# A change to a kernel

A Trainium2 kernel in raw Bass. Each change is traced through the code before it is run; then its result is given, and at the end why.

## The inputs

From the reference program:

~~~python
D_MODEL = 1024
BATCH = 1
SEQ = 512
DEPTH = 2
DEC_BATCH = 8
DEC_SEQ = 8
PAST_LEN = 512
PAGE_SIZE = 128
HEAD_DIM = 64
ML_HEADS = 4
RW_HEADS = 4
NSA_HEADS = 8
NSA_KV_HEADS = 2
NSA_GROUP = NSA_HEADS // NSA_KV_HEADS
ML_WIDTH = ML_HEADS * HEAD_DIM
RW_WIDTH = RW_HEADS * HEAD_DIM
NSA_WIDTH = NSA_HEADS * HEAD_DIM
KV_WIDTH = NSA_KV_HEADS * HEAD_DIM
MIX_WIDTH = ML_WIDTH + RW_WIDTH + NSA_WIDTH
ML_CHUNK = 64
ML_CONV = 4
ML_NORM_EPS = 1e-6
RW_LORA_W = 64
RW_LORA_A = 64
RW_LORA_G = 128
RW_GN_EPS = 64e-5
CMP_LEN = 32
CMP_STRIDE = 16
CMP_HID = 128
SEL_BLOCK = 64
SEL_TOPN = 8
WINDOW = 512
Q_BLOCK = 64
ROPE_THETA = 10000.0
D_FF = 2816
N_EXPERTS = 8
TOP_K = 2
D_EXP = 1408
RMS_EPS = 1e-6
NEG = -1e30
SEL_NEG = -1e9
FORCE_BONUS = 1e3
ML_COLS = 4 * ML_WIDTH + 2 * ML_HEADS
RW_COLS = 3 * RW_WIDTH + RW_LORA_W + RW_LORA_A + RW_LORA_G
NSA_COLS = NSA_WIDTH + 6 * KV_WIDTH + 3 * NSA_HEADS
N_IN = ML_COLS + RW_COLS + NSA_COLS
~~~

The reference program's inputs, by name, type and shape:

~~~text
x_prompt: float32 [1, 512, 1024]
x_sample: float32 [8, 8, 1024]
cache_nsa_kv: float32 [2, 40, 128, 4, 2, 64]
cache_win_kv: float32 [2, 8, 512, 2, 2, 64]
state_mlstm_C: float32 [2, 8, 4, 64, 64]
state_mlstm_n: float32 [2, 8, 4, 64]
state_mlstm_m: float32 [2, 8, 4]
state_mlstm_conv: float32 [2, 8, 3, 512]
state_rwkv_S: float32 [2, 8, 4, 64, 64]
state_rwkv_shift: float32 [2, 8, 1024]
page_table: int32 [8, 4]
norm_mix_w: float32 [2, 1024]
w_in: float32 [2, 1024, 3360]
ml_conv_w: float32 [2, 4, 512]
ml_conv_b: float32 [2, 512]
ml_b_i: float32 [2, 4]
ml_b_f: float32 [2, 4]
ml_norm_w: float32 [2, 256]
rw_mu: float32 [2, 1024]
rw_w0: float32 [2, 256]
rw_w2: float32 [2, 64, 256]
rw_a0: float32 [2, 256]
rw_a2: float32 [2, 64, 256]
rw_g2: float32 [2, 128, 256]
rw_k_k: float32 [2, 256]
rw_k_a: float32 [2, 256]
rw_r_k: float32 [2, 4, 64]
rw_ln_w: float32 [2, 256]
rw_ln_b: float32 [2, 256]
nsa_cmp_pos: float32 [2, 2, 32, 64]
nsa_cmp_w1: float32 [2, 2, 2048, 128]
nsa_cmp_w2: float32 [2, 2, 128, 64]
w_out: float32 [2, 1024, 1024]
norm_ffn_w: float32 [2, 1024]
ffn_w1: float32 [1, 1024, 2816]
ffn_w3: float32 [1, 1024, 2816]
ffn_w2: float32 [1, 2816, 1024]
moe_router: float32 [1, 1024, 8]
moe_w1: float32 [1, 8, 1024, 1408]
moe_w3: float32 [1, 8, 1024, 1408]
moe_w2: float32 [1, 8, 1408, 1024]
norm_final_w: float32 [1024]
~~~

## The kernel

This version passes the check below. Parts that the changes do not touch are left out, as marked.

~~~python
from contextlib import ExitStack
import numpy as np
import concourse.bass as bass
from concourse import mybir
F32 = mybir.dt.float32
F32R = mybir.dt.float32r
I32 = mybir.dt.int32
BF16 = mybir.dt.bfloat16
ALU = mybir.AluOpType
ACT = mybir.ActivationFunctionType
AX = mybir.AxisListType
P = 128
D = 1024
KD = D // P
SEQ = 512
# ... lines 16 to 21 left out
TILES = [(i * P, P) for i in range(PT)] + [(SEQ, NS_TOK)]
# ... lines 23 to 25 left out
HD = 64
CMP = 31
# ... lines 28 to 37 left out
RING = 11
# ... lines 39 to 44 left out
CNQ, CCK, CCV, CSK, CSV, CWK, CWV, CGATE = 16, 20, 21, 22, 23, 24, 25, 26
# ... lines 46 to 125 left out
def table_layout():
    at, col = {}, 0
    for k, v in tables().items():
        at[k] = (col, v.shape[0], v.shape[1])
# ... lines 130 to 146 left out
        self.buf, self.at, self.end = buf, start, end
    def take(self, *dims):
        n = int(np.prod(dims))
        assert self.at + n <= self.end, (self.at, n, self.end)
        v = self.buf[:, self.at:self.at + n]
        self.at += n
        if len(dims) == 2:
            v = v.rearrange("p (a b) -> p a b", b=dims[1])
        elif len(dims) == 3:
            v = v.rearrange("p (a b c) -> p a b c", b=dims[1], c=dims[2])
        elif len(dims) == 4:
            v = v.rearrange("p (a b c d) -> p a b c d", b=dims[1], c=dims[2], d=dims[3])
        return v
def build(nc, A):
    with ExitStack() as ctx:
# ... lines 162 to 172 left out
        def S(name):
            if name not in sems:
                part = name.startswith(FIRST)
                if name.startswith("moe_") and FFN_ONLY:
                    sems[name] = S(FFN_ONLY.pop())
                    return sems[name]
                if part or name.startswith(SECOND):
                    if used[part] == len(shared):
                        shared.append(ctx.enter_context(nc.semaphore(f"part_{len(shared)}")))
                    sems[name] = shared[used[part]]
                    used[part] += 1
                else:
                    sems[name] = ctx.enter_context(nc.semaphore(name))
            return sems[name]
# ... lines 187 to 195 left out
        def put_at(name, n_, at, dt=F32, rows=P):
            return nc.alloc_sbuf_tensor_at(name, [rows, n_], dt, offset=4 * at)
# ... lines 198 to 206 left out
        ident_h = put_at("ident_h", P, half_at, BF16)
        tri_h = put_at("tri_h", P, half_at + 64, BF16)
        head_h = put_at("head_h", 16, half_at + 128, BF16)
        stat_h = put_at("stat_h", 4 * 48, half_at + 136, BF16)
# ... lines 211 to 220 left out
        ps_buf = ctx.enter_context(nc.psum_tensor("ps_buf", [P, 8, 512], F32))
# ... lines 222 to 241 left out
        def tb(name, rows=None, lo=0):
            c, r, w = TAB[name]
            return tab[lo:(rows or r), c:c + w]
        ident = tb("ident")
        x = x_buf[:, :].rearrange("p (k t) -> p k t", t=T)
        hmix = n_buf[:, :].rearrange("p (k t) -> p k t", t=T)
# ... lines 248 to 251 left out
        cols = cols_buf[:, :].rearrange("p (k t) -> p k t", t=T)
# ... lines 253 to 258 left out
        n64 = sm.take(40)
# ... lines 260 to 266 left out
        gates = sm.take(5, 24)
# ... lines 268 to 280 left out
        assert sm.at <= 1400
        def V(name, k=0, lo=0, hi=P):
            c = VEC[name] + k
            return vec[lo:hi, c:c + 1]
        def bank(i, n=512, rows=P):
            return ps_buf[0:rows, i, 0:n]
# ... lines 287 to 299 left out
        RWPAD_AT = sp1.at - 8 * (1 + SEQ + NB * 9)
        R = cols_buf[:, CNQ * T:(CNQ + 8) * T].rearrange("p (k t) -> p k t", t=T)
        RU = cols[0:4, CGATE, :]
        RI = cols[32:36, CGATE, :]
        rows_sp = Space(arena, sp1.at, XL_AT)
# ... lines 305 to 312 left out
        pads = Space(arena, RWPAD_AT, sp1.at)
        rg = pads.take(2, T)
        rcumx = pads.take(2, T)
        RW_AT_ARENA = pads.at
# ... lines 317 to 324 left out
        GT = sp2.take(5, P)
# ... lines 326 to 355 left out
        def kr(j, i, which, n, lo=0, hi=P):
            o = 2 * TILES[i][0] + which * n
            return KR[lo:hi, j, o:o + n]
# ... lines 359 to 365 left out
        cvbd = sp4.take(2, 4 * HD)
# ... lines 367 to 371 left out
        after_cmp = Space(arena, sp4.at, ARENA)
        rtmp = sp4.take(T)
        rtmp2 = sp4.take(2 * P)
        sp5 = Space(arena, 0, 9 * 1024 + 256 + 4096 + 4 * 9 * CMP)
        lo_c = Space(cols_buf, 4 * T, CNQ * T)
        skq = [sp5.take(4, 512), lo_c.take(4, 512)]
        wkq = [sp5.take(4, 512), lo_c.take(4, 512)]
# ... lines 379 to 385 stand in the diff
        Cb = sp5b.take(4, 32)
        PTc = sp5b.take(4, P)
# ... lines 388 to 404 stand in the diff
        zero_buf = cols_buf[:, 2 * FC * T + 2 * T:2 * FC * T + 2 * T + D]
        htmp = Space(cols_buf, 2 * FC * T, NCH * T).take(2, T)
        def raw(slot, nk):
            return arena[:, slot * UNIT:slot * UNIT + nk * P]
        def part(slot, which, nk, size=UNIT):
            a = (2 * slot + which) * size
            return whl_buf[:, a:a + nk * P]
        def split_hi(a, slot, src, nk, size, *sig):
            a(nc.scalar.copy(part(slot, 0, nk, size), src), *sig)
# ... lines 414 to 420 left out
        def wide(b, w, m, start=True, stop=True, rows=P):
            for a_ in range(2):
                last = nc.tensor.matmul(ps_buf[0:rows, b + a_, 0:HALF], w, m[:, a_ * HALF:(a_ + 1) * HALF],
                                        start=start, stop=stop)
            return last
        def unit_products(slot, nk, size, xh, xl, b, before=None):
# ... lines 427 to 440 left out
        def norm_act(a, tag, rs, final=False):
# ... lines 442 to 453 left out
            if not final:
                for k in range(KD):
                    ac.wait_ge(S(tag + "_scaled"), k + 1)
                    a(ac.copy(XH[:, k, :], ntmp[:, k % 3, :]), S(tag + "_hi"))
# ... lines 458 to 463 left out
        def norm_dve(v, tag, rs, w, final=False):
# ... lines 465 to 471 left out
            v(ve.reciprocal(rs, rs))
            for k in range(KD + 1):
                if k < KD:
                    dst = hmix[:, k, :] if final else ntmp[:, k % 3, :]
# ... lines 476 to 517 left out
        def proj_act(a):
            for p_ in range(NCH):
# ... lines 520 to 526 left out
                if c >= CNQ + 8 and c < CGATE:
                    nc.scalar.wait_ge(S("rw_ready"), 1)
                if c < 4 or 8 <= c < 16:
                    pad, k, h = (qkpad, c, 3) if c < 4 else (rwpad, c - 8, 1)
                    a(nc.scalar.copy(pad[:, k, h:h + HALF], bank(b, HALF)))
                    a(nc.scalar.copy(pad[:, k, h + HALF:h + SEQ], bank(b + 1, rest)))
                    a(nc.scalar.copy(pad_s(pad, k, h, h), s64), S("proj_out"))
                elif c == CGATE:
                    a(nc.scalar.activation(halves(cols[:, c, :]), two(b), ACT.Identity, bias=V("gb")), S("proj_out"))
                elif CNQ <= c < CNQ + 4:
                    a(nc.scalar.mul(halves(cols[:, c, :]), two(b), SCALE), S("proj_out"))
                else:
                    a(nc.scalar.copy(halves(cols[:, c, :]), two(b)), S("proj_out"))
# ... lines 540 to 604 left out
        def onehot(h, n):
            return ident[0:4, h:h + 1].to_broadcast([4, n])
        def pairsel(j, lo=0):
            return tb(f"pair{j}", lo + 4, lo)
# ... lines 609 to 615 left out
        def rows_first_dve(v):
            ve = nc.vector
            ve.wait_ge(S("proj_out"), 1)
            v(ve.tensor_copy(r(RF), cols[32:36, CGATE, :]))
# ... lines 620 to 744 left out
        def ml_act(a):
            ac = nc.scalar
            for i, (t0, n) in enumerate(TILES):
                ac.wait_ge(S("ml_logd"), i + 1)
                ac.wait_ge(S("ml_spread_out"), 1)
                for h in range(4):
                    idx = (h % 2) * 2 + h // 2
                    a(ac.activation(DT[0:n, idx * n:idx * n + n], ps_buf[0:n, 0, h * n:h * n + n], ACT.Exp,
                                    bias=GT[0:n, i, h:h + 1]))
# ... lines 754 to 959 left out
        def rw_pe():
            pe = nc.tensor
            rounds = [0, 0]
            for group in RW_GROUPS:
                for s_, i in enumerate(group):
                    t0, n = TILES[i]
# ... lines 966 to 970 left out
                    for b, m, sig in ((0, nbt, "rw_prods"), (2, kht, "rw_prods2")):
                        for h in range(4):
                            j, f = h // 2, h % 2
                            lo, hi = 64 * f, 64 * f + 64
# ... lines 975 to 1039 left out
        def rw_tile_pe(i, s_):
            pe = nc.tensor
            t0, n = TILES[i]
# ... lines 1043 to 1107 left out
        def rw_act(a):
            for i, (t0, n) in enumerate(TILES):
                nc.scalar.wait_ge(S("rw_y"), i + 1)
                a(nc.scalar.copy(HB[0:n, 1, i, :].rearrange("p (j c) -> p j c", j=2), ps_buf[0:n, 4:6, 0:P]), S("rw_tile"))
        def rw_dve(v):
# ... lines 1113 to 1115 left out
            for group in RW_GROUPS:
                n, L = TILES[group[0]][1], levels(group[0])
                mask = tb("rwp" if n == P else "rws", n)[:, 0:2 * n].unsqueeze(1).to_broadcast([n, 2, 2 * n])
                def lev(k):
                    return tb("lev", n)[:, P * k:P * k + n].unsqueeze(1).to_broadcast([n, 4, n])
# ... lines 1121 to 1126 left out
                for s_, i in enumerate(group):
# ... lines 1128 to 1130 left out
                    v(ve.tensor_tensor(q4(Dt[s_]), q4(Dt[s_]), ident[0:n, 0:n].unsqueeze(1).to_broadcast([n, 4, n]), ALU.add),
# ... lines 1132 to 1165 left out
        def rw_tile_dve(v, i):
            ve = nc.vector
            t0, n = TILES[i]
            def spread(dst, j, which, sig):
                v(ve.tensor_tensor(dst, kr(j, 4, which, 64).unsqueeze(1).to_broadcast([P, NB, 64]),
# ... lines 1171 to 1193 left out
            if i == 4:
                for j in range(2):
                    if j:
                        ve.wait_ge(S("rw_add"), 1)
                    for m, src in ((umask, XU[0:64, 1, P * j:P * j + P]), (vmask, TK[0:64, 4, 512 + P * j:512 + P * j + P])):
                        v(ve.tensor_tensor(m[0:64], src.unsqueeze(1).to_broadcast([64, NB, P]),
                                           tb("segsb", 64).unsqueeze(2).to_broadcast([64, NB, P]), ALU.mult))
# ... lines 1201 to 1205 left out
                for j in range(2):
# ... lines 1207 to 1209 left out
                    v(ve.tensor_tensor(S0s[:, j], S0s[:, j], prod[:, j, 4:12].unsqueeze(2).to_broadcast([P, NB, P]), ALU.mult))
                ve.sem_inc(S("rw_final"), 1)
        def head_norm_step(v, m, k):
            ve = nc.vector
            hb = h_buf[:, 1280 * m:1280 * m + 1280].rearrange("p (g d) -> p g d", d=HD)
            mean, var = n64[:, 20 * m:20 * m + 20], n64b[:, 20 * m:20 * m + 20]
            if k == 1:
                v(ve.tensor_reduce(mean, hb, AX.X, ALU.add))
                v(ve.tensor_scalar(mean, mean, 1.0 / HD, None, ALU.mult))
            if k == 2:
                v(ve.tensor_tensor(hb, hb, mean.unsqueeze(2).to_broadcast([P, 20, HD]), ALU.subtract))
            if k == 3:
                v(ve.tensor_tensor(hsq, hb, hb, ALU.mult))
            if k == 4:
                v(ve.tensor_reduce(var, hsq, AX.X, ALU.add))
                v(ve.tensor_scalar(var, var, 1.0 / HD, 64e-5 if m else 1e-6, ALU.mult, ALU.add), S("hn_var"))
            if k == 6:
                ve.wait_ge(S("hn_root"), m + 1)
                v(ve.reciprocal(var, var))
                v(ve.tensor_tensor(hb, hb, var.unsqueeze(2).to_broadcast([P, 20, HD]), ALU.mult), S("hn_done"))
        def hn_dve(v, m):
            ve = nc.vector
            for j in range(2):
                ve.wait_ge(S("hn_T"), 2 * (1 - m) + j + 1)
                for a0, b0 in ((0, SEQ), (SEQ, T)):
                    b = bank(2 * j + (a0 > 0), b0 - a0)
                    o = hmix[:, 2 * m + j, a0:b0]
                    if m == 0:
                        v(ve.scalar_tensor_tensor(o, b, V("mlw", j), cols[:, CO + j, a0:b0], ALU.mult, ALU.mult))
                    else:
                        v(ve.tensor_scalar(o, b, V("lnw", j), V("lnb", j), ALU.mult, ALU.add))
                        v(ve.tensor_tensor(o, o, rcumx[:, j, a0:b0], ALU.add))
                        v(ve.tensor_tensor(o, o, rg[:, j, a0:b0], ALU.mult))
# ... lines 1243 to 1247 left out
        def hn_pe(m):
# ... lines 1249 to 1251 left out
            for j in range(2):
                for i, (t0, n) in enumerate(TILES):
                    o = ps_buf[:, 2 * j, t0:t0 + n] if i < 4 else ps_buf[:, 2 * j + 1, 0:n]
                    last = pe.transpose(o, HB[0:n, m, i, P * j:P * j + P], ident[0:n, 0:n])
                last.then_inc(S("hn_T"), 1)
        ROPED = [(CNQ, 0), (CNQ + 1, 1), (CNQ + 2, 2), (CNQ + 3, 3), (CSK, None), (CWK, None)]
        def cmp_pe():
            pe = nc.tensor
            def rope_pe(r_):
                if r_ >= 2:
                    pe.wait_ge(S("rope_out"), r_ - 1)
                wide(4 + 2 * (r_ % 2), tb("rot"), cols[:, ROPED[r_][0], :]).then_inc(S("rope_rot"), 1)
# ... lines 1264 to 1272 left out
            for w, c in enumerate((CSV, CWV)):
                for i, (t0, n) in enumerate(TILES):
                    o = ps_buf[0:n, 4 + 2 * w, i * P:i * P + P] if i < 4 else ps_buf[0:n, 5 + 2 * w, 0:P]
                    last = pe.transpose(o, cols[:, c, t0:t0 + n], ident)
# ... lines 1277 to 1279 left out
            for q in range(2):
                last = pe.matmul(ps_buf[:, 5, 256 + 24 * q:280 + 24 * q], rtmp2[64:88, P * q:P * q + P], ident[64:88, 64:88],
# ... lines 1282 to 1295 left out
        def cmp_act(a):
            ac = nc.scalar
            a(ac.activation(cols[64:88, CGATE, :], cols[64:88, CGATE, :], ACT.Sigmoid))
            for i in range(4):
                a(ac.copy(rtmp2[64:88, 0:256].rearrange("p (b i t) -> p b i t", i=4, t=TS)[:, :, i, :],
                          cols[64:88, CGATE, SEQ:T].rearrange("p (b t) -> p b t", t=TS)), S("at_gspread"))
            for u in (2, 3):
# ... lines 1303 to 1310 stand in the diff
                for i in range(4):
                    s_ = cols[:, CNQ + i, SEQ:T] if src is None else qrot[:, i, SEQ:T]
                    dst = qrs[:, w, :].rearrange("p (b i t) -> p b i t", i=4, t=TS)[:, :, i, :]
                    a(ac.copy(dst, s_.rearrange("p (b t) -> p b t", t=TS)))
            for u in range(2):
                ac.wait_ge(S("cmp_sum"), u + 1)
                a(ac.activation(hid[:, u, :], hid[:, u, :], ACT.Silu, bias=posb[:, u:u + 1]), S("cmp_silu"))
        def cmp_dve(v):
            ve = nc.vector
            for r_, (c, q) in enumerate(ROPED):
                ve.wait_ge(S("rope_rot"), r_ + 1)
                b = 4 + 2 * (r_ % 2)
                dst = cols[:, c, :] if q is None else qrot[:, q, :]
                v(ve.tensor_tensor(halves(rtmp), two(b), halves(tb("sin")), ALU.mult))
# ... lines 1325 to 1331 stand in the diff
                v(ve.tensor_tensor(sg24, ps_buf[:, 5, 256 + 24 * q:280 + 24 * q], tb("rowi"), ALU.mult))
                v(ve.tensor_reduce(sgate[:, q, :, :], sg24.rearrange("p (g i k) -> p g k i", g=2, i=4), AX.X, ALU.add),
                  *([S("at_rows_out")] if q else []))
            for u in range(2):
                ve.wait_ge(S("cmp_hid"), u + 1)
                hidden_sum_dve(v, u, S("cmp_sum"))
            ve.wait_ge(S("cmp_kv"), 1)
            for g in range(2):
                v(ve.tensor_copy(ckT[64 * g:64 * g + 64, 0:9 * CMP], ps_buf[64 * g:64 * g + 64, g, 0:9 * CMP]))
                v(ve.tensor_copy(cvt[0:CMP, :, g, :], ps_buf[0:CMP, 2 + g, :].rearrange("p (s d) -> p s d", s=8)))
                for h in range(4):
# ... lines 1343 to 1364 stand in the diff
                              start=True, stop=False)
                for g in range(2):
                    last = pe.matmul(ps_buf[:, b + g, n - P:n], ident_h[:, :], tri_h[:, :], start=False, stop=True)
                last.then_inc(S("at_scores"), 1)
            def chunk(u, c, b, at, first=False):
                w, h = HEADS[u]
                n = SEQ - P * c
                for g in range(2):
                    lo = 64 * g
# ... lines 1374 to 1384 stand in the diff
            def score_set(u, m):
                k = 3 * u + m
                b = set_banks(k)
                w, h = HEADS[u]
                if k >= 2:
                    pe.wait_ge(S("at_exp"), k - 1)
                if m == 0:
                    last = chunk(u, 0, b, 0, u == 0)
                elif m == 1:
# ... lines 1394 to 1418 stand in the diff
                    for g in range(2):
                        lo = 64 * g
                        last = pe.matmul(ps_buf[:, 4 + g, P * i + 32 * h:P * i + 32 * h + 32],
                                         cols[lo:lo + 64, CNQ + h, P * i:P * i + P],
                                         ckT[lo:lo + 64, 8 * CMP:9 * CMP + 1], start=True, stop=True)
            last.then_inc(S("at_c_scores"), 1)
            for s_ in range(len(PAIRS)):
                pair_scores(s_)
                if s_ == C_TURN:
                    pe.wait_ge(S("at_c_p"), 1)
                    for g in range(2):
                        for i in range(PT):
# ... lines 1431 to 1464 stand in the diff
            for u in range(len(HEADS)):
                for m in range(3):
                    b = set_banks(3 * u + m)
# ... lines 1468 to 1490 stand in the diff
                return Pc[:, g].rearrange("p (i h) k -> p i h k", i=4)
            v(ve.memset(mrow_h[:, :], 0.0), S("at_clear"))
            ve.wait_ge(S("at_c_scores"), 1)
            for g in range(2):
                v(ve.tensor_tensor(c_view(g), bank(4 + g).rearrange("p (i h k) -> p i h k", i=4, h=4), c_rows("cma"), ALU.add))
            v(ve.tensor_reduce(ctop, Pc, AX.X, ALU.max))
            v(ve.tensor_tensor(Pc, Pc, ctop.unsqueeze(3).to_broadcast([P, 2, 16, 32]), ALU.subtract), S("at_c_max"))
# ... lines 1498 to 1502 left out
            v(ve.tensor_reduce(ctot, Pc, AX.X, ALU.add))
            v(ve.tensor_scalar(ctot, ctot, 1e-30, None, ALU.max))
            v(ve.reciprocal(ctot, ctot))
            for g in range(2):
                v(ve.tensor_tensor(ctot[:, g].rearrange("p (i h) -> p i h", i=4),
                                   ctot[:, g].rearrange("p (i h) -> p i h", i=4), gates[:, 0:4, 12 * g:12 * g + 12:3], ALU.mult))
# ... lines 1509 to 1533 stand in the diff
        def sa_pe():
            pe = nc.tensor
            def scores(u):
                br, q, g = SU[u]
                lo = 64 * g
                kq, kc = (skq, CSK) if br == 1 else (wkq, CWK)
# ... lines 1540 to 1547 left out
                for b in range(4):
                    pe.matmul(ps_buf[32 * b:32 * b + 32, k, 0:512], qrs[lo:lo + 64, 1, 128 * q + 32 * b:128 * q + 32 * b + 32],
                              kq[q][lo:lo + 64, b, :], start=True, stop=True)
                pe.matmul(bank(k + 1, 64), qrs[lo:lo + 64, 1, 128 * q:128 * q + 128], cols[lo:lo + 64, kc, SEQ:T],
                          start=True, stop=True).then_inc(S("sa_scores"), 1)
            def turn(u):
# ... lines 1554 to 1556 left out
                for c in range(4):
                    pe.transpose(ps_buf[:, 4, P * c:P * c + P], Sb[:, u % 3, P * c:P * c + P], ident)
                pe.transpose(ps_buf[0:64, 5, 0:P], Sb[:, u % 3, SEQ:T], ident).then_inc(S("sa_T"), 1)
            def weigh(u):
                br, q, g = SU[u]
                lo = 64 * g
                vq, vt = (svq, svt) if br == 1 else (wvq, wvt)
                pe.wait_ge(S("sa_PT"), u + 1)
                if u >= 2:
                    pe.wait_ge(S("sa_acc"), u - 1)
                for c in range(4):
                    for b in range(4):
                        pe.matmul(ps_buf[32 * b:32 * b + 32, 6 + u % 2, 0:64], PTb[:, u % 3, c, 32 * b:32 * b + 32],
                                  vq[q][:, b, c, lo:lo + 64], start=c == 0, stop=False)
                for b in range(4):
                    last = pe.matmul(ps_buf[32 * b:32 * b + 32, 6 + u % 2, 0:64], PTb[0:64, u % 3, 4, 32 * b:32 * b + 32],
                                     vt[0:64, lo:lo + 64], start=False, stop=True)
                last.then_inc(S("sa_pv"), 1)
            for g, q in CU:
                lo = 64 * g
                for b in range(4):
                    last = pe.matmul(ps_buf[32 * b:32 * b + 32, 6 + g, 32 * q:32 * q + CMP],
                                     qrs[lo:lo + 64, 0, 128 * q + 32 * b:128 * q + 32 * b + 32],
                                     ckT[lo:lo + 64, CMP * (4 * q + b):CMP * (4 * q + b) + CMP], start=True, stop=True)
# ... lines 1581 to 1583 left out
            for m in range(4):
                last = pe.transpose(ps_buf[0:CMP, 6, P * m:P * m + P], Cb[:, m, 0:CMP], ident)
# ... lines 1586 to 1598 left out
            for s_ in range(2, NSU + 2):
# ... lines 1600 to 1605 left out
                weigh(s_ - 2)
            pe.wait_ge(S("sa_acc"), NSU)
            for q in range(2):
                last = pe.transpose(ps_buf[:, 6, P * q:P * q + P], osamp[:, q, :], ident)
            last.then_inc(S("sa_oT"), 1)
        def sa_act(a):
            ac = nc.scalar
            def turned(u):
# ... lines 1614 to 1616 left out
                a(ac.copy(PTb[:, u % 3, 0:4, :], bank(4).rearrange("p (c t) -> p c t", t=P)))
                a(ac.copy(PTb[0:64, u % 3, 4, :], ps_buf[0:64, 5, 0:P]), S("sa_PT"))
            def exponentials(u):
                ac.wait_ge(S("sa_max"), u + 1)
                a(ac.activation(Sb[:, u % 3, :], Sb[:, u % 3, :], ACT.Exp, bias=stat[:, u % 4, 1:2],
                                accum_out=stat[:, u % 4, 2:3]), S("sa_exp"))
            ac.wait_ge(S("sa_c_max"), 1)
            a(ac.activation(Cb[:, :, 0:CMP], Cb[:, :, 0:CMP], ACT.Exp), S("sa_c_exp"))
            exponentials(0)
            ac.wait_ge(S("sa_c_T"), 1)
            a(ac.copy(PTc[0:CMP, :, :], ps_buf[0:CMP, 6, :].rearrange("p (m t) -> p m t", m=4)), S("sa_c_PT"))
# ... lines 1628 to 1631 left out
        def sa_dve(v):
            ve = nc.vector
            def masked(u):
# ... lines 1635 to 1639 left out
                if br == 1:
                    v(ve.tensor_tensor(w[:, 0:512].rearrange("p (s k) -> p s k", s=8),
                                       bank(k).rearrange("p (s k) -> p s k", s=8),
                                       kbias[:, 2 * g + q, :].unsqueeze(2).to_broadcast([P, 8, HD]), ALU.add))
                else:
                    v(ve.tensor_copy(w[:, 0:512], bank(k)))
                    v(ve.tensor_tensor(w[:, 0:8], w[:, 0:8], tb("winm"), ALU.add))
                v(ve.tensor_tensor(w[:, SEQ:T], bank(k + 1, 64), tb("newm")[:, 64 * q:64 * q + 64], ALU.add))
                v(ve.tensor_reduce(stat[:, u % 4, 1:2], w, AX.X, ALU.max, negate=True), S("sa_max"))
            def add(u):
# ... lines 1650 to 1652 left out
                v(ve.reciprocal(st[:, 3:4], st[:, 2:3]))
# ... lines 1654 to 1656 left out
                v(ve.scalar_tensor_tensor(o, bank(6 + u % 2, 64), st[:, 3:4], o, ALU.mult, ALU.add), S("sa_acc"))
            def rows4(w, n):
                return w.unsqueeze(2).to_broadcast([P, 4, n])
            rank = tb("rank")[:, 0:6].unsqueeze(1).to_broadcast([P, 4, 6])
# ... lines 1661 to 1663 left out
            for g in range(2):
                v(ve.tensor_reduce(cmax[:, 2 * g:2 * g + 2], raw_c[g], AX.X, ALU.max))
            for g in range(2):
                v(ve.tensor_tensor(Cb[:, 2 * g:2 * g + 2, 0:CMP], raw_c[g],
                                   cmax[:, 2 * g:2 * g + 2].unsqueeze(2).to_broadcast([P, 2, CMP]), ALU.subtract),
# ... lines 1669 to 1671 left out
            v(ve.tensor_reduce(csum, Cb[:, :, 0:CMP], AX.X, ALU.add))
            v(ve.reciprocal(csum, csum))
# ... lines 1674 to 1677 left out
            for g in range(2):
                v(ve.tensor_tensor(osamp[:, :, 64 * g:64 * g + 64],
                                   ps_buf[:, 7, 128 * g:128 * g + 128].rearrange("p (q d) -> p q d", q=2),
                                   sgate[:, :, g, 0].unsqueeze(2).to_broadcast([P, 2, HD]), ALU.mult))
            ve.wait_ge(S("sa_c_same"), 1)
            v(ve.tensor_copy(imps, ps_buf[:, 6, 64:100].rearrange("p (m k) -> p m k", m=4)), S("sa_c_done"))
            v(ve.tensor_reduce(ifew, imps[:, :, 1:7], AX.X, ALU.min))
            v(ve.tensor_tensor(iw, imps[:, :, 1:7], rows4(ifew, 6), ALU.is_equal))
            v(ve.tensor_tensor(iw, iw, rank, ALU.mult))
            v(ve.tensor_reduce(ifew, iw, AX.X, ALU.max))
# ... lines 1688 to 1694 left out
            for q in range(2):
                for h in range(4):
                    v(ve.tensor_copy(hmix[:, 4 + h, SEQ + 32 * q:SEQ + 32 * q + 32].rearrange("p (b t) -> p b t", t=TS),
# ... lines 1698 to 1706 left out
        def wo_act(a, turned=False):
            for k in range(KD):
                if k >= 2:
                    nc.scalar.wait_ge(S("wo_x"), k - 1)
                a(nc.scalar.copy(split_v[:, k % 2, :], hmix[:, k, :]), S("wo_x_hi"))
# ... lines 1712 to 1735 left out
        def wo_dve(v, sets=3):
            ve = nc.vector
            for k in range(KD):
                ve.wait_ge(S("wo_x_hi"), k + 1)
                v(ve.tensor_tensor(XL[:, k, :], hmix[:, k, :], split_v[:, k % 2, :].bitcast(F32), ALU.subtract))
# ... lines 1741 to 1937 left out
        def high_part(n):
            at = 2048 * (n % 2)
            return high_bufs[n // 2 % 2][:, at:at + unit_cols(n % BLOCK_UNITS)]
        def low_part(n):
            at = 2048 * (n % RING)
# ... lines 1943 to 2048 left out
        def moe_act():
            ac = nc.scalar
            def silu(b, g):
# ... lines 2052 to 2055 left out
                ac.activation(SE[:, gi % 2, 0:n], bank(2 * (gi % 2), n), ACT.Silu).then_inc(S("moe_silu"), 1)
            def turned(b, g):
                gi = 3 * b + g
                ac.wait_ge(S("moe_hT"), gi + 1)
                ac.copy(HTH[:, 4 * g:4 * g + FG[g] // P, :],
                        bank(4 + gi % 2, FG[g]).rearrange("p (f t) -> p f t", t=P)).then_inc(S("moe_ht"), 1)
            def high(n):
                if n < BLOCK_UNITS * NBK:
# ... lines 2064 to 2067 left out
                    ac.copy(high_part(n), ring[:, 2048 * slot:2048 * slot + unit_cols(n % BLOCK_UNITS)])\
# ... lines 2069 to 2073 left out
            for b in range(NBK):
# ... lines 2075 to 2089 left out
                ac.copy(YB[:, b % 2, :].rearrange("p (h c) -> p h c", h=2), ps_buf[:, 6:8, 0:512]).then_inc(S("moe_y"), 1)
                ac.wait_ge(S("moe_y"), b + 1)
                ac.dma_start(A["ys"][P * b:P * b + P], YB[:, b % 2, :]).then_inc(S(f"moe_ys_{b % 2}"), 16)
        def moe_dve(v):
            ve = nc.vector
            nffn = vec[:, VEC["nffn"]:VEC["nffn"] + KD]
            def xbt(b):
# ... lines 2097 to 2099 left out
                v(ve.tensor_tensor(XBT, src, nffn.unsqueeze(2).to_broadcast([P, KD, P]), ALU.mult))
                v(ve.tensor_copy(XBH[:, b % 2], XBT))
                v(ve.tensor_tensor(XBL[:, b % 2], XBT, XBH[:, b % 2].bitcast(F32), ALU.subtract), S("moe_xbt"))
            def low(n):
                if n < BLOCK_UNITS * NBK:
                    ve.wait_ge(S("moe_hi"), n + 1)
                    at = 2048 * (n % RING)
                    ve.tensor_tensor(low_part(n), ring[:, at:at + unit_cols(n % BLOCK_UNITS)], high_part(n).bitcast(F32),
# ... lines 2108 to 2111 left out
            def turned_low(b, g):
                gi = 3 * b + g
                ve.wait_ge(S("moe_ht"), gi + 1)
                f = slice(4 * g, 4 * g + FG[g] // P)
                ve.tensor_tensor(HTL[:, f, :], bank(4 + gi % 2, FG[g]).rearrange("p (f t) -> p f t", t=P),
                                 HTH[:, f, :].bitcast(F32), ALU.subtract).then_inc(S("moe_htl"), 1)
            def gated(b, g):
# ... lines 2119 to 2122 left out
                ve.tensor_tensor(HE[:, gi % 2, 0:n], SE[:, gi % 2, 0:n], bank(2 * (gi % 2) + 1, n), ALU.mult)\
# ... lines 2124 to 2142 left out
        def fin_dve(v):
            ve = nc.vector
            ve.wait_ge(S("moe_wfin"), 16)
            for i in range(5):
# ... lines 2147 to 2154 left out
                v(ve.reciprocal(frs[0:n, i:i + 1], frs[0:n, i:i + 1]))
                v(ve.scalar_tensor_tensor(XT[0:n, i, :], XT[0:n, i, :], frs[0:n, i:i + 1], WFIN[0:n, :], ALU.mult, ALU.mult),
                  S("moe_fin"))
        def fin_act(a):
            ac = nc.scalar
            for i in range(5):
                n = tok(i)
                ac.wait_ge(S("moe_added"), i + 1)
                a(ac.activation(sq_buf[0:n, 0:D], XT[0:n, i, :], ACT.Square, accum_out=fsum[0:n, i:i + 1]), S("moe_fsum"))
# ... lines 2164 to 2230 left out
        def clear(tag):
# ... lines 2232 to 2235 left out
            else:
                own = {s.num for n, s in sems.items() if not n.startswith(("g_", "layer_", "half_"))}
# ... lines 2238 to 2258 left out
        with nc.Block() as block:
            @block.vector
            def _(eng):
# ... lines 2262 to 2266 left out
                eng.wait_ge(S("g_in"), 48)
                g0 = Chain(eng, S("g_chain_dve"))
                g0(nc.vector.memset(gates, 0.0))
                g0(nc.vector.tensor_copy(mlp_h[:, :], tb("mlp")))
                g0(nc.vector.tensor_copy(mls_h[:, :], tb("mls")[:, 0:NS_TOK]))
                g0(nc.vector.tensor_copy(ident_h[:, :], ident))
                g0(nc.vector.tensor_copy(tri_h[:, :], tb("tri")))
# ... lines 2274 to 2279 stand in the diff
                        v = Chain(eng, S("dve_chain"))
                        eng.wait_ge(S("small_in"), 48)
                        norm_dve(v, "mix_norm", rstd, lambda k: V("nmix", k))
                    proj_dve(v, l)
                    meet(eng, "dve")
                    ml_dve(v)
# ... lines 2286 to 2398 left out
            def _(eng):
# ... lines 2400 to 2469 left out
                for i, (t0, n) in enumerate(TILES):
                    eng.wait_ge(S("moe_fin"), i + 1)
                    eng.dma_start(A["o_y"][t0:t0 + n], XT[0:n, i, :]).then_inc(S("g_y"), 16)
# ... lines 2473 to 2489 left out
def pack(inp):
# ... lines 2491 to 2493 left out
    at, w = table_layout()
# ... lines 2495 to 2503 left out
    cols = np.array(in_columns())
# ... lines 2505 to 2624 left out
~~~

## The check

Each version is built for the chip and then run in the instruction-level simulator with its race detector on. The run must end, and the outputs must be finite and agree with the reference within bounds. A version can fail by a data race, a semaphore race, a deadlock, NaN or inf, wrong values, a read of memory that it has not written, or a refusal by the build. The simulator fills memory that was never written with NaN and refuses most reads of bytes that still belong to an earlier tile. The race detector takes semaphore waits and drains, with what follows from them, as order. Queue order serves between TensorE's matmuls and transposes, except in the row-tile case below; on another engine it does not order a compute instruction's write after an earlier compute instruction's read, whatever the distance. It also counts as data races, when nothing orders them, two engines on one PSUM bank and 32-partition quadrant, reads included; two matmuls from different row tiles of one tiling mode into one bank and quadrant; and two Pool instructions in which different Q7 cores both read or both write the same 16 partitions, the cores being counted from each operand's start partition. A wait on an engine's compute instruction covers its earlier compute instructions. Most reads of SBUF or PSUM bytes last written under another tensor's name are refused, padding included.

## Change 1, to the kernel above

~~~diff
--- before.py
+++ after.py
@@ -379,7 +379,7 @@
         svq = [sp5.take(4, PAGES, P), lo_c.take(4, PAGES, P)]
         wvq = [sp5.take(4, 4, P), after_cmp.take(4, 4, P)]
         PTs = sp5.take(2, 2, 1280)
-        gsb = sp5.take(2, 512)
+        sp5.take(1024)
         sp5b = Space(arena, 4 * 2048, 9 * 1024 + 256 + 4096 + 4 * 9 * CMP)
         Sb = sp5b.take(3, T)
         PTb = sp5b.take(3, 5, P)
@@ -388,17 +388,19 @@
         phase1 = Space(arena, 4 * 2048, 4 * 2048 + 2 * 2 * 1280)
         Pc = phase1.take(2, 16, 32)
         PcT = phase1.take(2, SEQ)
-        scaled = lo_c.take(512)
+        phase1.take(512)
+        unused = phase1.take(SEQ)
+        lo_c.take(512)
         early = Space(cols_buf, lo_c.at - 512, lo_c.at)
         negmax = early.take(4, 16)
         maxrest = early.take(4, 16)
         ctop = early.take(2, 16)
         ctot = early.take(2, 16)
+        weight = early.take(4, 16)
         mrow_h = put_at("mrow_h", SEQ, place["cols"] + lo_c.at, BF16)
         lo_c.take(256)
         late_h = Space(h_buf, 0, 2560)
-        vaug = late_h.take(2, 4, 4 * HD)
-        coef = late_h.take(512)
+        vrow = late_h.take(2, 4, P)
         qrot = Space(cols_buf, 0, 4 * T).take(4, T)
         sp6 = Space(arena, 9 * UNIT, XL_AT)
         sg = sp6.take(2, T)
@@ -1303,8 +1305,7 @@
                 a(ac.activation(hid[:, u, :], hid[:, u, :], ACT.Silu, bias=posb[:, u:u + 1]), S("cmp_silu"))
             ac.wait_ge(S("at_vrows"), 1)
             for w, dst in enumerate((svt, wvt)):
-                a(ac.copy(vaug[:, w].rearrange("p i (b d) -> p i b d", d=HD)[:, :, 0::3, :],
-                          bank(4 + 2 * w).rearrange("p (i g d) -> p i g d", i=4, g=2)))
+                a(ac.copy(vrow[:, w].rearrange("p i c -> p (i c)"), bank(4 + 2 * w)))
                 a(ac.copy(dst[0:64, :], ps_buf[0:64, 5 + 2 * w, 0:P]))
             ac.sem_inc(S("at_vrows_out"), 1)
             for w, src in ((0, None), (1, qrot)):
@@ -1325,7 +1326,6 @@
                 v(ve.tensor_tensor(dst, cols[:, c, :], tb("cos"), ALU.mult))
                 v(ve.tensor_tensor(dst, dst, rtmp, ALU.add), S("rope_out"))
             v(ve.memset(cvbd, 0.0))
-            v(ve.memset(vaug.rearrange("p w i (b d) -> p (w i) b d", d=HD)[:, :, 1:3, :], 1.0))
             v(ve.memset(ckT[:, 9 * CMP:], 0.0))
             ve.wait_ge(S("at_gates"), 1)
             for q in range(2):
@@ -1343,22 +1343,22 @@
                     r_ = slice(32 * h, 32 * h + CMP)
                     v(ve.tensor_copy(cvbd[r_, g, 64 * h:64 * h + 64], ps_buf[r_, 4 + g, 0:64]))
         PAIRS = [(i, w, h) for i in range(PT) for w in range(2) for h in range(4)]
-        HEADS = [(w, h) for w in range(2) for h in range(4)]
+        HEADS = [(w, h) for h in range(4) for w in range(2)]
         CHUNK_AT = (0, 512, 1024, 896)
-        C_TURN, C_WEIGH = 8, 16
+        C_TURN = 10
         def keys(w):
             return CSK if w == 0 else CWK
         def set_banks(k):
             return 2 * ((k + 1) % 2)
-        def out_banks(u):
-            return 4 + 2 * (u % 2)
+        def pair_banks(s_):
+            return (0, 2, 6)[s_ % 3]
         def at_pe():
             pe = nc.tensor
             def pair_scores(s_):
                 i, w, h = PAIRS[s_]
-                t0, n, b = P * i, P * (i + 1), 2 * (s_ % 2)
-                if s_ >= 2:
-                    pe.wait_ge(S("at_max"), s_ - 1)
+                t0, n, b = P * i, P * (i + 1), pair_banks(s_)
+                if s_ >= 3:
+                    pe.wait_ge(S("at_total"), s_ - 2)
                 for g in range(2):
                     lo = 64 * g
                     pe.matmul(bank(b + g, n), qrot[lo:lo + 64, h, t0:t0 + P], cols[lo:lo + 64, keys(w), 0:n],
@@ -1374,11 +1374,11 @@
                     pe.matmul(ps_buf[:, b + g, at:at + n], cols[lo:lo + 64, keys(w), P * c:P * c + P],
                               qrot[lo:lo + 64, h, P * c:SEQ], start=True, stop=False)
                 if first:
-                    pe.wait_ge(S("at_mrows"), 1)
+                    pe.wait_ge(S("at_mrows"), 2)
                 for g in range(2):
-                    j = 8 * w + 2 * h + g
-                    pe.matmul(ps_buf[:, b + g, at:at + n], head_h[:, j:j + 1].to_broadcast([P, P]),
-                              mrow_h[:, P * c:SEQ], start=False, stop=False)
+                    j, lo = 8 * w + 2 * h + g, 64 * g
+                    pe.matmul(ps_buf[:, b + g, at:at + n], head_h[lo:lo + 64, j:j + 1].to_broadcast([64, P]),
+                              mrow_h[lo:lo + 64, P * c:SEQ], start=False, stop=False)
                 for g in range(2):
                     last = pe.matmul(ps_buf[:, b + g, at:at + P], tri_h[:, :], ident_h[:, :], start=False, stop=True)
                 return last
@@ -1394,25 +1394,18 @@
                     chunk(u, 1, b, 0)
                     last = chunk(u, 3, b, 384)
                 else:
-                    chunk(u, 2, b, 0)
-                    a0 = 64 + 3 * h + w + 1
-                    for a_ in range(2):
-                        for g in range(2):
-                            last = pe.matmul(ps_buf[64 * g:64 * g + 64, b + a_, 256:512],
-                                             ident[64:88, a0 + 12 * g:a0 + 12 * g + 1].to_broadcast([24, HD]),
-                                             cols[64:88, CGATE, 256 * a_:256 * a_ + 256], start=True, stop=True)
+                    last = chunk(u, 2, b, 0)
                 last.then_inc(S("at_set"), 1)
-            def weigh(u, g):
+            def weigh(u, m):
                 w, h = HEADS[u]
-                if g == 0:
-                    pe.wait_ge(S("at_exp"), 3 * u + 3)
-                    if u >= 2:
-                        pe.wait_ge(S("at_acc"), u - 1)
-                for c in range(4):
+                pe.wait_ge(S("at_exp"), 3 * u + m + 1)
+                for c in ((0,), (1, 3), (2,))[m]:
                     n = SEQ - P * c
-                    last = pe.matmul(ps_buf[:, out_banks(u) + g, P * c:SEQ], vaug[:, w, c, P * g:P * g + P],
-                                     PTs[:, u % 2, g, CHUNK_AT[c]:CHUNK_AT[c] + n], start=c == 0, stop=c == 3)
-                if g:
+                    for g in range(2):
+                        lo = 64 * g
+                        last = pe.matmul(ps_buf[lo:lo + 64, 4 + h, P * c:SEQ], vrow[:, w, c, lo:lo + 64],
+                                         PTs[:, u % 2, g, CHUNK_AT[c]:CHUNK_AT[c] + n], start=False, stop=w == 1 and c == 2)
+                if m == 2:
                     last.then_inc(S("at_pv"), 1)
             for i in range(PT):
                 for h in range(4):
@@ -1431,34 +1424,43 @@
                             last = pe.transpose(ps_buf[:, 4 + g, P * i:P * i + P],
                                                 Pc[:, g, 4 * i:4 * i + 4, :].rearrange("p h k -> p (h k)"), ident)
                     last.then_inc(S("at_c_T"), 1)
-                if s_ == C_WEIGH:
-                    pe.wait_ge(S("at_c_PT"), 1)
-                    for h in range(4):
-                        for g in range(2):
-                            last = pe.matmul(ps_buf[64 * g:64 * g + 64, 4 + h, 0:SEQ], cvbd[:, g, 64 * h:64 * h + 64],
-                                             PcT[:, g, :], start=True, stop=True)
-                    last.then_inc(S("at_c_pv"), 1)
+            pe.wait_ge(S("at_c_PT"), 1)
+            pe.wait_ge(S("at_total"), len(PAIRS))
+            for h in range(4):
+                for g in range(2):
+                    pe.matmul(ps_buf[64 * g:64 * g + 64, 4 + h, 0:SEQ], cvbd[:, g, 64 * h:64 * h + 64],
+                              PcT[:, g, :], start=True, stop=False)
             pe.wait_ge(S("at_stat"), 1)
             for i in range(PT):
-                last = pe.matmul(ps_buf[0:48, 0, P * i:P * i + P], stat_h[:, 48 * i:48 * i + 48], ident_h[:, :],
-                                 start=True, stop=True)
+                for g in range(2):
+                    last = pe.matmul(ps_buf[64 * g:64 * g + 48, 2 * g, P * i:P * i + P], stat_h[:, 48 * i:48 * i + 48],
+                                     ident_h[:, :], start=True, stop=True)
             last.then_inc(S("at_rows"), 1)
-            pe.wait_ge(S("at_max"), len(PAIRS))
-            pe.wait_ge(S("at_c_out"), 1)
             for u in range(len(HEADS) + 1):
                 for m in range(3):
                     if u < len(HEADS):
                         score_set(u, m)
-                    if u and m < 2:
+                    if u:
                         weigh(u - 1, m)
         def at_act(a):
             ac = nc.scalar
+            def total(s_):
+                i, w, h = PAIRS[s_]
+                n, b = P * (i + 1), pair_banks(s_)
+                ac.wait_ge(S("at_max"), s_ + 1)
+                for g in range(2):
+                    j = 8 * w + 2 * h + g
+                    a(ac.activation(unused[:, 0:n], ps_buf[:, b + g, 0:n], ACT.Exp, bias=negmax[:, i, j:j + 1],
+                                    accum_out=weight[:, i, j:j + 1]), *([S("at_total")] if g else []))
             ac.wait_ge(S("at_c_max"), 1)
             a(ac.activation(Pc, Pc, ACT.Exp), S("at_c_exp"))
-            ac.wait_ge(S("at_c_T"), 1)
-            a(ac.copy(PcT, ps_buf[:, 4:6, 0:SEQ]), S("at_c_PT"))
-            ac.wait_ge(S("at_c_pv"), 1)
-            a(ac.copy(hmix[:, 4:8, 0:SEQ], ps_buf[:, 4:8, 0:SEQ]), S("at_c_out"))
+            for s_ in range(len(PAIRS)):
+                total(s_)
+                if s_ == C_TURN:
+                    ac.wait_ge(S("at_c_T"), 1)
+                    a(ac.copy(PcT, ps_buf[:, 4:6, 0:SEQ]), S("at_c_PT"))
+            ac.wait_ge(S("at_weight"), 1)
+            a(ac.activation(weight, weight, ACT.Ln), S("at_ln"))
             ac.wait_ge(S("at_clear"), 1)
             ac.wait_ge(S("at_rows"), 1)
             a(ac.copy(mrow_h[0:48, :], ps_buf[0:48, 0, 0:SEQ]), S("at_mrows"))
@@ -1468,23 +1470,16 @@
                     ac.wait_ge(S("at_set"), 3 * u + m + 1)
                     if u >= 2 and m == 0:
                         ac.wait_ge(S("at_pv"), u - 1)
-                    if m < 2:
-                        ac.activation(PTs[:, u % 2, :, 512 * m:512 * m + 512], ps_buf[:, b:b + 2, 0:512], ACT.Exp)\
-                            .then_inc(S("at_exp"), 1)
-                    else:
-                        if u >= 2:
-                            ac.wait_ge(S("at_acc"), u - 1)
-                        ac.copy(gsb[:, u % 2, :].rearrange("p (a t) -> p a t", a=2), ps_buf[:, b:b + 2, 256:512])\
-                            .then_inc(S("at_gate"), 1)
-                        a(ac.activation(PTs[:, u % 2, :, 1024:1280], ps_buf[:, b:b + 2, 0:256], ACT.Exp), S("at_exp"))
+                    at, n = 512 * m, 256 if m == 2 else 512
+                    a(ac.activation(PTs[:, u % 2, :, at:at + n], ps_buf[:, b:b + 2, 0:n], ACT.Exp), S("at_exp"))
         def at_dve(v):
             ve = nc.vector
             def top(s_):
                 i, w, h = PAIRS[s_]
-                b = 2 * (s_ % 2)
+                b = pair_banks(s_)
                 ve.wait_ge(S("at_scores"), s_ + 1)
-                ve.tensor_reduce(negmax[:, i, 8 * w + 2 * h:8 * w + 2 * h + 2], ps_buf[:, b:b + 2, 0:P * (i + 1)], AX.X,
-                                 ALU.max, negate=True).then_inc(S("at_max"), 1)
+                v(ve.tensor_reduce(negmax[:, i, 8 * w + 2 * h:8 * w + 2 * h + 2], ps_buf[:, b:b + 2, 0:P * (i + 1)], AX.X,
+                                   ALU.max, negate=True), S("at_max"))
             def c_rows(name):
                 return tb(name).rearrange("p (i k) -> p i k", i=4).unsqueeze(2).to_broadcast([P, 4, 4, 32])
             def c_view(g):
@@ -1509,25 +1504,25 @@
             v(ve.tensor_tensor(Pc, Pc, ctot.unsqueeze(3).to_broadcast([P, 2, 16, 32]), ALU.mult), S("at_c_p"))
             for s_ in range(4, len(PAIRS)):
                 top(s_)
-            ve.wait_ge(S("at_max"), len(PAIRS))
+            ve.wait_ge(S("at_total"), len(PAIRS))
+            v(ve.reciprocal(weight, weight))
+            branch = gates[:, 0:4, :].rearrange("p i (g h k) -> p i h g k", g=2, h=4)
+            for w in range(2):
+                half_ = weight[:, :, 8 * w:8 * w + 8].rearrange("p i (h g) -> p i h g", g=2)
+                v(ve.tensor_tensor(half_, half_, branch[:, :, :, :, 1 + w], ALU.mult))
+            v(ve.tensor_scalar(weight, weight, 1e-37, None, ALU.max), S("at_weight"))
+            ve.wait_ge(S("at_ln"), 1)
+            v(ve.tensor_tensor(negmax, negmax, weight, ALU.add))
             sh = stat_h[:, :].rearrange("p (i k) -> p i k", i=4)
             v(ve.tensor_copy(sh[:, :, 0:16], negmax))
             v(ve.tensor_tensor(maxrest, negmax, sh[:, :, 0:16], ALU.subtract))
             v(ve.tensor_copy(sh[:, :, 16:32], maxrest))
             v(ve.tensor_tensor(sh[:, :, 32:48], maxrest, sh[:, :, 16:32], ALU.subtract), S("at_stat"))
-            for u in range(len(HEADS)):
-                w, h = HEADS[u]
-                b = out_banks(u)
-                ve.wait_ge(S("at_pv"), u + 1)
-                ve.reciprocal(coef[0:64], ps_buf[64:128, b, :]).then_inc(S("at_recip"), 1)
-                ve.reciprocal(coef[64:128], ps_buf[0:64, b + 1, :]).then_inc(S("at_recip"), 1)
-                ve.wait_ge(S("at_gate"), u + 1)
-                ve.wait_ge(S("at_recip"), 2 * u + 2)
-                v(ve.tensor_tensor(coef, coef, gsb[:, u % 2, :], ALU.mult))
-                for g in range(2):
-                    r_ = slice(64 * g, 64 * g + 64)
-                    v(ve.tensor_tensor(scaled[r_], ps_buf[r_, b + g, :], coef[r_], ALU.mult), *([S("at_acc")] if g else []))
-                v(ve.tensor_tensor(hmix[:, 4 + h, 0:SEQ], hmix[:, 4 + h, 0:SEQ], scaled, ALU.add))
+            ve.wait_ge(S("at_rows"), 1)
+            v(ve.tensor_copy(mrow_h[64:112, :], ps_buf[64:112, 2, 0:SEQ]), S("at_mrows"))
+            for h in range(4):
+                ve.wait_ge(S("at_pv"), 2 * h + 2)
+                v(ve.tensor_copy(hmix[:, 4 + h, 0:SEQ], ps_buf[:, 4 + h, :]))
         CU = [(g, q) for g in range(2) for q in range(2)]
         SU = [(br, q, g) for br in (2, 1) for q in range(2) for g in range(2)]
         NSU = len(SU)
@@ -2274,6 +2269,8 @@
                 g0(nc.vector.memset(head_h[:, :], 0.0))
                 g0(nc.vector.tensor_tensor(n64[0:48, 0:16], tb("ident", 48)[:, 0:16], tb("ident", 48)[:, 16:32], ALU.add))
                 g0(nc.vector.tensor_tensor(head_h[0:48, :], n64[0:48, 0:16], tb("ident", 48)[:, 32:48], ALU.add))
+                g0(nc.vector.tensor_tensor(n64[64:112, 0:16], ident[64:112, 64:80], ident[64:112, 80:96], ALU.add))
+                g0(nc.vector.tensor_tensor(head_h[64:112, :], n64[64:112, 0:16], ident[64:112, 96:112], ALU.add))
                 for l in range(DEPTH):
                     meets["dve"] = 0
                     if l:
~~~

### Trace

1. The diff, hunk by hunk.
 - Allocation: `gsb` becomes a bare take of 1024; `unused` sits in `phase1`; `scaled` becomes a bare take of 512; `weight` sits in `early`; `vaug` and `coef` give way to `vrow`.
 - `cmp_act` and `cmp_dve`: plain copy of banks 4 and 6 into `vrow`; the ones memset goes.
 - Schedule constants: `HEADS` runs h-major, `C_TURN` is 10, `pair_banks` gives 0, 2, 6; `pair_scores` waits on `at_total`.
 - `chunk`: waits `at_mrows` for 2; `head_h` and `mrow_h` are read in 64-row halves.
 - `score_set` and `weigh`: gate matmuls gone; PV accumulates into bank 4+h.
 - PE tail: compressed PV moved after the pairs; stat rows go to bank 0 and bank 2.
 - `at_act`: `total`, `Ln`, single exp per set.
 - `at_dve`: weights folded into `negmax`; second half of `mrow_h` copied by DVE; final copy to `hmix`.
 - Setup: rows 64..111 of `head_h`.

2. Space. `phase1` starts at 8192 and ends at 13312. It takes 1024 + 1024 + 512 + 512 = 3072 columns, which fits, and `unused` occupies 10752..11264. `early` takes 64 + 64 + 32 + 32 + 64 = 256 of 512. `vrow` takes 1024 of 2560. The two bare takes keep the later addresses of `sp5` and `lo_c` as they were.

3. Overlap of `PTs` (8192..13312) with `Pc`, `PcT` and `unused`. Can the first exp overwrite `PcT` under the compressed PV? ACT waits `at_set` 1, which a PE instruction later than those matmuls increments, so that wait covers them. `unused` and `PTs` are both written by ACT through its chain `a(...)`. Closed.

4. Pair scores. For s_=0, 1, 2 the banks are 0/1, 2/3 and 6/7. At s_=3 the banks are 0/1 and the wait is `at_total` >= 1, meaning `total(0)` is done. `total(0)` itself waited on `at_max` 1, so both readers are covered. At s_=31 the wait is 29, so `total(28)` is done, and 28 % 3 = 31 % 3 = 1. Is the first use of banks 6/7 at s_=2 ordered behind the ACT copies of `bank(6)` and `ps_buf[0:64, 7, ...]`? Those copies precede `ac.sem_inc(S("at_vrows_out"), 1)`; its waiter stands in left-out lines, so this one stays open.

5. Deadlock around the compressed branch. DVE signals `at_c_max` before tops 0..3 (in left-out lines, since the printed loop starts at 4). ACT waits for that, does exp, then `total(0)`. PE needs `at_total` 1 for pair 3. PE waits `at_c_p` after `pair_scores(10)`; that pair needs `at_total` 8, hence `top(7)`, which DVE issues after `at_c_p`. ACT takes `total(10)` and then waits `at_c_T`, which PE gives without needing pair 11. Pair 13 needs 11 totals, already given. No cycle.

6. `weight`. Each column j = 8w + 2h + g for each i gets one `accum_out`, which is 4 × 16 = 64 values, all written before `at_total` reaches 32. DVE then reciprocates, multiplies by `branch` and clamps at 1e-37; ACT takes `Ln` after `at_weight`; DVE adds after `at_ln`. The pattern `half_` is [P, 4, 4, 2] and `branch[:, :, :, :, 1 + w]` has the same shape. Closed.

7. Compressed PV. PE waits `at_c_PT` (ACT has read banks 4/5) and `at_total` 32 (banks 6/7 are free). Each bank 4+h gets a `start=True` matmul per 64-partition half. The Trainium skill's PSUM page says the clear covers a bank and the quadrants written, so the halves do not disturb each other, and the later `start=False` matmuls add. Each half is closed by w=1, c=2, m=2. `at_pv` reaches 2h+2 exactly when head h has both branches, so the copy to `hmix` waits for the right count.

8. `head_h` and `mrow_h` halves. Rows 48..63 and 112..127 are zero from the two memsets; rows 64..111 of `head_h` come from an identity block at columns 64..111 in three groups of 16. The operands start at partition 64 and span 48. `mrow_h` rows 64..111 come from the DVE copy, rows 0..47 from ACT after `at_clear`. `wait_ge(at_mrows, 2)` with one increment from each engine can be met only by both. Closed.

9. PSUM banks of the stat rows. The matmuls write `ps_buf[64 * g:64 * g + 48, 2 * g, ...]`: g=0 is bank 0, partitions 0..47; g=1 is bank 2, partitions 64..111. The last one increments `at_rows`. The readers are ACT, `ps_buf[0:48, 0, 0:SEQ]`, and DVE, `ve.wait_ge(S("at_rows"), 1)` then `mrow_h[64:112, :]` from `ps_buf[64:112, 2, 0:SEQ]`.
 What does PE write next? `score_set(0, 0)` has k=0 and b = `set_banks(0)` = 2 * (1 % 2) = 2. `if k >= 2` is false, so there is no wait. It calls `chunk(0, 0, 2, 0, True)`. In that function the first loop is `pe.matmul(ps_buf[:, b + g, at:at + n], ..., start=True, stop=False)`: for g=0 it writes bank 2, all 128 partitions, columns 0..511. Only after this loop comes `if first: pe.wait_ge(S("at_mrows"), 2)`.

10. Is anything else between the stat matmuls and that write? The printed tail goes from `last.then_inc(S("at_rows"), 1)` straight to `for u in range(len(HEADS) + 1)`. The removed waits `at_max` and `at_c_out` stood there, and neither would concern the DVE copy anyway. `at_stat` comes before the stat matmuls. So the PE write to bank 2 and the DVE read of bank 2, partitions 64..111, have only a common predecessor, the last stat matmul; no wait puts either before the other. Before the change only bank 0 held the rows, and k=0 used banks 2/3, which kept the early matmuls clear of it; bank 0 is first rewritten at k=1, behind the `at_mrows` wait. The new bank 2 copy lacks that protection.

11. Consequence. The PE write and the DVE read overlap in the same bytes as well as the same bank and quadrants 2 and 3. The skill's PSUM page describes this pairing of a TensorE write and a VectorE read as a collision that the chip does not arbitrate. If PE goes first, the rows for g=1 would hold raw scores, so values would be wrong too, but the missing order exists whatever the timing.

12. Remaining places. `weigh(u-1, m)` waits `at_exp` 3(u-1)+m+1 and `score_set` k waits k-1, with no cycle. Reuse of `PTs[:, u % 2]` waits `at_pv` u-1. No further fault found.

13. Weighing. The build and the semaphore counts look sound, and the open item of step 4 cannot be settled from the printed lines. The fault of steps 9 and 10 is present on every schedule in the first layer: PE overwrites bank 2 with nothing ordering it after the DVE copy of the g=1 maximum rows. The forecast is a data race on PSUM bank 2.

Verdict before the run: it fails with a data race (chance of passing: 3 in 100).

### Result

The version failed with a data race.

~~~text
PsumBankConflict: PSUM bank conflict (core 0): DVE READ(ps_buf) and the earlier PE WRITE(ps_buf) both use PSUM bank 2, partitions 64-95, and nothing orders them: the earlier instruction is PE instruction #2320 and engine DVE is only synchronized with PE instructions through #2319.
Prior Instruction I-12648 :  PE Matmult out=[dt.float32@ps_buf_set+1024:[[4096, 128], [1, 512]]] in=[dt.float32@cols_buf_52_set:[[15552, 64], [1, 512]], dt.float32@cols_buf_52_set+12672:[[15552, 64], [1, 128]]] start_tensor_calc=True stop_tensor_calc=False tile_size=(64, 128) tile_position=(0, 0) 
Current Instruction I-1677 : DVE TensorCopy wait:S[part_18]>=1 out=[dt.bfloat16@mrow_h_88_set+32768:[[512, 48], [1, 512]]] in=[dt.float32@ps_buf_set+263168:[[4096, 48], [1, 512]]]  update:S[dve_chain]++1
~~~

## Trying a fix

Steps 9 and 10 found this. PE #2320 is the g=0 score matmul of `chunk(0, 0, 2, 0, True)` into bank 2; I-1677 is the DVE copy into `mrow_h[64:112, :]`. Bank 1, unlike bank 2, is rewritten only at k=1, behind the `at_mrows` wait.

~~~diff
--- before.py
+++ after.py
@@ -1434,5 +1434,5 @@
             for i in range(PT):
                 for g in range(2):
-                    last = pe.matmul(ps_buf[64 * g:64 * g + 48, 2 * g, P * i:P * i + P], stat_h[:, 48 * i:48 * i + 48],
+                    last = pe.matmul(ps_buf[64 * g:64 * g + 48, g, P * i:P * i + P], stat_h[:, 48 * i:48 * i + 48],
                                      ident_h[:, :], start=True, stop=True)
             last.then_inc(S("at_rows"), 1)
@@ -1520,5 +1520,5 @@
             v(ve.tensor_tensor(sh[:, :, 32:48], maxrest, sh[:, :, 16:32], ALU.subtract), S("at_stat"))
             ve.wait_ge(S("at_rows"), 1)
-            v(ve.tensor_copy(mrow_h[64:112, :], ps_buf[64:112, 2, 0:SEQ]), S("at_mrows"))
+            v(ve.tensor_copy(mrow_h[64:112, :], ps_buf[64:112, 1, 0:SEQ]), S("at_mrows"))
             for h in range(4):
                 ve.wait_ge(S("at_pv"), 2 * h + 2)
~~~

The stat rows now use banks 0 and 1, while k=0 writes banks 2 and 3. PE passes the wait for both `at_mrows` increments before k=1 rewrites banks 0 and 1. Earlier readers of bank 1 are covered by `at_total` 32. No count or space total changes. The remaining risk is a later fault hidden by this one, such as the values of the folded weights or the handover of banks 4 to 7 to the sampled branch. Chance of passing: 88 in 100.

The patched version passed the check.

The run confirms that bank 1 removes the race and that no other fault stops the check; the patched version was not run on a chip. The patch cures the fault: both copies precede the rewrite. It adds no wait and gives up nothing of the change. The try's "only at k=1" names the first rewrite: `set_banks(k)` gives 0 for each odd k. Moving the `at_mrows` wait above the first loop of `chunk` would also put both copies before the score matmuls; that was not run.

## Why change 1 failed

The deciding rule is in the message and the Trainium skill's PSUM page: two engines on one bank and quadrant need an order. Before the change only bank 0 held the rows, and the `at_mrows` wait in the first chunk came before its rewrite. That page reports an error and wrong read data from such a collision, and a late copy would read raw scores, so a chip can be harmed too (not run).

The trace in hindsight. The forecast was right by the right cause. Steps 9 and 10 decided it, and both hold. Recounted: `phase1` 3072 columns, `early` 256, pair 31 behind 29 totals, pair 13 behind 11.

Step 4 left the first use of banks 6/7 open on left-out lines; the patched version keeps that use and passed, so in the simulator it is settled. Its pass also settles steps 5 and 8 there. Step 5 placed tops 0..3 in left-out lines.

To carry over. When a second engine is given its own PSUM staging rows, check which bank and quadrants the producer's next matmuls write before they reach the wait for that engine's copy, since a wait inside the first chunk protects only what follows it.
